# A change to a kernel

A Trainium2 kernel in raw Bass. Each change is traced through the code before it is run; then its result is given, and at the end why.

## The inputs

From the reference program:

~~~python
D_MODEL = 1024
BATCH = 1
SEQ = 256
DEPTH = 1
D_MIX = D_MODEL
SC_WIDTH = D_MIX // 4
SC_GROUPS = 4
SC_KERNEL = 3
GDN_WIDTH = D_MIX // 2
GDN_HEADS = 4
GDN_HEAD_DIM = GDN_WIDTH // GDN_HEADS
GDN_CONV = 4
GDN_CHUNK = 64
SB_WIDTH = D_MIX - SC_WIDTH - GDN_WIDTH
SB_HEADS = 4
SB_HEAD_DIM = SB_WIDTH // SB_HEADS
SB_BLOCK = 128
D_FF = 256 * ((8 * D_MODEL // 3 + 255) // 256)
FFN_CONV = 3
NORM_EPS = 1e-6
SPLIT_SIZES = (SC_WIDTH, SC_WIDTH, SC_WIDTH,
               GDN_WIDTH, GDN_WIDTH, GDN_WIDTH, GDN_WIDTH, GDN_HEADS, GDN_HEADS,
               SB_WIDTH, SB_WIDTH, SB_WIDTH)
D_IN_PROJ = 3 * SC_WIDTH + 4 * GDN_WIDTH + 2 * GDN_HEADS + 3 * SB_WIDTH
HEAD_DIM = 64
N_DIFF_HEADS = D_MODEL // 256
DIFF_WIDTH = N_DIFF_HEADS * 2 * HEAD_DIM
N_NAT_HEADS = D_MODEL // 128
NAT_WIDTH = N_NAT_HEADS * HEAD_DIM
MIX_WIDTH = DIFF_WIDTH + NAT_WIDTH
GRID_W = 64
NAT_KH_MAX = 8
NAT_KW = 16
Q_BLOCK = 128
N_EXPERTS = 32
TOP_K = 4
D_FF_EXPERT = D_MODEL
MOE_BLOCK = 128
def setup_inputs(seed=0):
    out = dict(first_inputs(seed))
    for name, value in second_inputs(seed + 1).items():
        if name != "x":
            out[name + "_2"] = value
    return out
def setup_inputs(seed=0):
    import zlib
    import numpy as np
    out = dict(_drawn_inputs(seed))
    spreads = {}
    factors = {'g_post_mix_2': 2.681,
     'lam_k2_2': 8.0,
     'g_subln_2': 2.942,
     'nat_rpb_2': 5.052,
     'g_post_ffn_2': 8.0,
     'b1_2': 8.0,
     'b2_2': 8.0}
    for name, (base, spread) in spreads.items():
        noise = np.random.default_rng([zlib.crc32(name.encode()), seed]).standard_normal(out[name].shape)
        drawn = base * np.exp(spread * noise) if base else spread * noise
        out[name] = __import__('jax').numpy.asarray(drawn.astype(out[name].dtype))
    for name, factor in factors.items():
        out[name] = (out[name] * factor).astype(out[name].dtype)
    return out
~~~

## The kernel

This version passes the check below. Parts that the changes do not touch are left out, as marked.

~~~python
from contextlib import ExitStack
import numpy as np
import concourse.bass as bass
from concourse import mybir
F32 = mybir.dt.float32
I32 = mybir.dt.int32
BF16 = mybir.dt.bfloat16
F32R = mybir.dt.float32r
ALU = mybir.AluOpType
ACT = mybir.ActivationFunctionType
AX_X = mybir.AxisListType.X
P = 128
D = 1024
L = 256
KC = D // P
T = L // P
DFF = 2816
# ... lines 18 to 21 left out
NE = 32
# ... lines 23 to 26 left out
NPIECE = 4096
PIN, PADA, PMO, PUP, PDN, PIN2, POUT = 7, 12, 2, 11, 6, 6, 2
FIRST = dict(inp=0)
# ... lines 30 to 36 left out
NSLOT1, NLOW, NSLOT = 4, 8, 9
# ... lines 38 to 51 left out
NVEC = _at
def first_block_and_moe(nc, consts, vecs, stream, bada, rows, natb, w1, w2, b1, b2, x, out):
    ctx = ExitStack()
    with ctx:
# ... lines 56 to 60 left out
        flat = ctx.enter_context(nc.psum_tensor("acc", [P, 8 * 512], F32))
        sems = {}
        def S(name):
            if name not in sems:
                sems[name] = ctx.enter_context(nc.semaphore(name))
            return sems[name]
# ... lines 67 to 84 left out
        def at(off, n):
            assert off >= LOW or off + n <= LOW
            return low[:, off:off + n] if off < LOW else high_part[:, off - LOW:off - LOW + n]
# ... lines 88 to 91 left out
        ring = three(at(0, NLOW * NPIECE), NLOW)
        WORK = NSLOT1 * NPIECE
# ... lines 94 to 96 left out
        HT = three(at(base + 4096, 2048), KC)
        YT = three(at(base + 6144, 2048), KC)
        CST, VEC = base + 8192, base + 8192 + NCONST
        BC = VEC + NVEC
        EX = BC + 3072
        assert TOTAL - EX >= 5632 + 150
        WFIN, G1B, G2B = (at(BC + 1024 * i, 1024) for i in range(3))
        def const(name):
            o, w = CO[name]
            return at(CST + o, w)
        def vec(name):
            o, w = VO[name]
            return at(VEC + o, w)
        ident, ones, before, after = const("ident"), const("ones"), const("before"), const("after")
        upto, same = const("upto"), const("same")
        level = three(const("level"), 6)
        def W(i, n=1024):
            return at(WORK + 1024 * i, n)
# ... lines 115 to 127 left out
        MODC = small(32)
        GW1, GW2 = small(8), small(8)
# ... lines 130 to 132 left out
        KT, QT, VT, GZ, ABC, BBC, EG, DT, MLT, ATM, XI, XIT, KB, KD, VB, WT = (W(i) for i in range(16))
# ... lines 134 to 138 left out
        SB1 = at(base + 4096, 768)
        SB2 = at(base + 4096 + 768, 768)
        MODR = at(base + 2048, 1536)
        SCREP = at(base + 4096 + 1536, 256)
# ... lines 143 to 149 stand in the diff
        DO = W(13)
        DSQ = W(14)
        DRS = W(15)
        def r32(name, off, n):
            return nc.alloc_sbuf_tensor_at(name, [P, n], F32R, offset=mem_at + 4 * off)[:, :]
        HI = [r32(f"w_hi{i}", WORK + 8192 + NPIECE * i, NPIECE) for i in range(2)]
        LO = [r32(f"w_lo{s}", NPIECE * s, NPIECE) for s in range(NSLOT1)]
        XHI, XLO = three(r32("x_hi", base + 6144, 2048), KC), three(r32("x_lo", base + 4096, 2048), KC)
        GTHI, GTLO = r32("gt_hi", WORK, 22 * L), r32("gt_lo", EX, 22 * L)
        WAB = [r32("ab_hi", EX, 64), r32("ab_lo", EX + 64, 64)]
        SPLIT = [n for part, count in (("inp", PIN), ("up", PUP), ("dn", PDN), ("in2", PIN2))
                 for n in range(FIRST[part], FIRST[part] + count)]
# ... lines 162 to 170 stand in the diff
            return at(tmp[0] - n, n)
        LG, MASK, EE, GATE, PM = (three(temp(64), T) for _ in range(5))
# ... lines 173 to 177 left out
        B2 = at(tmp[0], 1024)
        GLU, LIN, SIG, HID, AT = (temp(256) for _ in range(5))
# ... lines 180 to 185 left out
        slot_base = [len([n for n in range(NSTREAM) if n % NSLOT1 == s]) if s < NSLOT1 else 0 for s in range(NSLOT)]
        ESTEP = 3
        EPIECES = 6 * ESTEP
        NTURN = NE // ESTEP
        assert EPIECES % NSLOT == 0
# ... lines 191 to 196 stand in the diff
            eng.wait_ge(S(f"slot{n % NSLOT1}_loaded"), 16 * taken(n))
            return ring[:, n % NSLOT1, :]
        def used(n):
            for part, one, ends in (("out", "out_k", "out_done"), ("in2", "proj2", None), ("dn", "down_k", "down_done"),
                                    ("up", "up", None), ("mo", "mo_k", "mo_done"), ("ada", "ada", None), ("inp", "proj", None)):
                if n >= FIRST[part]:
                    j = n - FIRST[part]
                    if part in ("inp", "in2"):
                        return S(one), 2 * j + 2
                    if part == "ada":
                        return S(one), j // 4 + 1
                    if part == "up":
                        return S(one), j + 1
                    last = {"mo": PMO, "dn": PDN, "out": POUT}[part] - 1
                    return (S(ends), 4) if j == last else (S(one), j + 1)
        @block.sync
        def _(sp):
            sp.dma_start(at(base, 2048), x).then_inc(S("x_in"), 16)
            sp.dma_start(at(CST, NCONST), consts).then_inc(S("const_in"), 16)
            sp.dma_start(at(VEC, NVEC), vecs).then_inc(S("vec_in"), 16)
            def load(n):
                if n >= NSLOT1:
                    sp.wait_ge(*used(n - NSLOT1))
                sp.dma_start(ring[:, n % NSLOT1, :], stream[n]).then_inc(S(f"slot{n % NSLOT1}_loaded"), 16)
            for n in range(FIRST["ada"]):
                load(n)
            sp.dma_start(at(BC, 3072), rows).then_inc(S("rows_in"), 16)
            sp.wait_ge(S("xT"), 4)
# ... lines 225 to 236 stand in the diff
                sp.dma_start(slot_of(n), src.rearrange("a p n -> (a p) n"))\
                  .then_inc(S(f"slot{n % NSLOT}_loaded"), 16)
            early = [s for s in range(NSLOT1) if (s - NSTREAM) % NSLOT1 < NSLOT1 - POUT]
            for n in early + list(range(NSLOT1, NLOW)) + [s for s in range(NSLOT1) if s not in early]:
                if n < NSLOT1:
                    sp.wait_ge(*used(NSTREAM - NSLOT1 + (n - NSTREAM) % NSLOT1))
                elif n == NSLOT1:
                    sp.wait_ge(*step("y_diff"))
# ... lines 245 to 251 stand in the diff
            with sp.Fori(0, NTURN) as i:
                for j in range(EPIECES):
                    sp.wait_ge(S("wused"), EPIECES * i + j + 1)
                    expert_piece(i, NSLOT + j)
            for n in range(NSLOT + NTURN * EPIECES, NE * 6):
                sp.wait_ge(S("wused"), n - NSLOT + 1)
                expert_piece(0, n)
            for t in range(T):
                sp.wait_ge(S("x5"), t + 1)
                sp.dma_start(out[:, 1024 * t:1024 * t + 1024], X[:, t, :]).then_inc(S("stored"), 16)
            sp.wait_ge(S("stored"), 32)
        def pe_norm(i):
            pe = nc.tensor
            pe.wait_ge(S("xn"), T * i)
            if i == 1:
                pe.wait_ge(S("const_in"), 16)
            for k in range(KC):
                for t in range(T):
                    o = 512 * (k // 2) + 256 * (k % 2) + 128 * t
                    last = nc.tensor.transpose(flat[:, o:o + 128], XN[:, t, 128 * k:128 * k + 128], ident)
# ... lines 272 to 279 stand in the diff
                for t in range(T):
                    for h in range(2):
                        last = nc.tensor.matmul(bank(first_bank + 2 * t + h), lhs[:, k, 128 * t:128 * t + 128],
                                                wp[:, 1024 * (k % 4) + 512 * h:1024 * (k % 4) + 512 * h + 512],
                                                start=(k == 0), stop=(k == nk - 1))
                        if k == nk - 1:
                            last.then_inc(S(done), 1)
                if k % 4 == 3 and k < nk - 1:
                    last.then_inc(S(done.replace("done", "k")), 1)
        def split_columns(i, slot, hi, regions, norm=None):
            first = [len(regions) == 2 or j % 2 == 0 for j in range(len(regions))]
            wh, wl = three(hi, KC), three(slot, KC)
            xh, xl = XHI, XLO
            def one(o, cols, t, w, x, **flags):
                if t is None:
                    return nc.tensor.matmul(o, w[:, k, cols], x[:, k, :], **flags)
                return nc.tensor.matmul(o, x[:, k, 128 * t:128 * t + 128], w[:, k, cols], **flags)
            nc.tensor.wait_ge(S("hi_ready"), i + 1)
# ... lines 298 to 304 stand in the diff
            nc.tensor.wait_ge(S("lo_ready"), i + 1)
            lasts = []
            for o, cols, t in regions:
                for k in range(KC):
                    last = one(o, cols, t, wl, xh, start=False, stop=(k == KC - 1), skip_group_check=True)
                lasts.append(last)
            return lasts
        def conv_free(eng, g):
            if g < 6:
                eng.wait_ge(S("gconv_done"), g + 1)
            elif g < 9:
                eng.wait_ge(S("proj_act"), g - 5)
            elif g == 9:
                eng.wait_ge(*step("sc_prod"))
            else:
                eng.wait_ge(S("proj_act"), g - 6)
        @block.tensor
        def _(pe):
            mm = nc.tensor.matmul
            pe_norm(1)
            for j in range(PIN):
                regions = []
# ... lines 327 to 535 left out
            pe.wait_ge(S("gtb_in"), 2)
            pe.wait_ge(*step("y_sc"))
            pe.wait_ge(*step("y_gdn"))
            pe_rows(FIRST["mo"], KC, YT, "mo_done")
            pe_norm(2)
            def up(j, i, slot, hi, norm=None):
                o = 512 * (4 + 2 * (j % 2))
                regions = [(flat[:, o + 256 * c:o + 256 * c + 256], slice(128 * c, 128 * c + 128), None) for c in range(4)]
                split_columns(i, slot, hi, regions, norm)[-1].then_inc(S("up"), 1)
            i0 = SPLIT.index(FIRST["up"])
            for j in range(UPEEL):
                if j >= 2:
                    pe.wait_ge(S("fconv_done"), 2 * (j - 1))
                up(j, i0 + j, LO[(FIRST["up"] + j) % NSLOT1], HI[(i0 + j) % 2], norm=2 if j == 0 else None)
            with pe.Fori(0, (PUP - UPEEL) // NSLOT1) as i:
# ... lines 551 to 563 stand in the diff
                        for g in (gh, gl):
                            for h in range(2):
                                o = 1024 * (k % 4) + 512 * h
                                last = mm(bank(2 * t + h), g[:, k, 128 * t:128 * t + 128], wh[:, o:o + 512],
                                          start=(k == 0 and g is gh), stop=False)
                last.then_inc(S("hi_used"), 1)
                pe.wait_ge(S("lo_ready"), i + 1)
                for t in range(T):
                    for h in range(2):
                        for k in ks:
                            o = 1024 * (k % 4) + 512 * h
                            last = mm(bank(2 * t + h), gh[:, k, 128 * t:128 * t + 128], wl[:, o:o + 512],
                                      start=False, stop=(k == 2 * PUP - 1))
                        if j == PDN - 1:
                            last.then_inc(S("down_done"), 1)
# ... lines 579 to 581 left out
            for j in range(PIN2):
                n = FIRST["in2"] + j
                i = SPLIT.index(n)
                regions = []
# ... lines 586 to 595 left out
                lasts[len(lasts) // 2 - 1].then_inc(S("proj2"), 1)
                lasts[-1].then_inc(S("proj2"), 1)
# ... lines 598 to 678 left out
            for i, a in enumerate((PM, GATE)):
# ... lines 680 to 690 left out
                o = 2048 + 128 + NPMAX * t
                last = mm(flat[:, o:o + NPMAX], GTT[0:32, 128 * t:128 * t + 128], OH[0:32], start=True, stop=True)
# ... lines 693 to 699 stand in the diff
                       start=True, stop=False, skip_group_check=True)
            def gather():
# ... lines 702 to 749 left out
            def one_pass(p, loaded, release):
# ... lines 751 to 767 left out
                last.then_inc(S("at"), 1)
# ... lines 769 to 779 left out
            def expert(i, j):
                def loaded(r):
                    n = 6 * j + r
                    s = n % NSLOT
                    pe.wait_ge(S(f"slot{s}_loaded"), 16 * (EPIECES // NSLOT) * i + 16 * (slot_base[s] + n // NSLOT + 1))
                    return slot_of(n)
                first = pe.value_load(passes[0:1, bass.ds(ESTEP * i + j, 1)], min_val=0, max_val=NPMAX - 1)
                more = pe.value_load(passes[0:1, bass.ds(ESTEP * i + j + NE, 1)], min_val=0, max_val=L // CAP - 1)
# ... lines 788 to 794 left out
            for j in range(NE - NTURN * ESTEP):
                expert(NTURN, j)
            n_passes = pe.value_load(passes[0:1, 64:65], min_val=NE, max_val=NPMAX - 1)
            pe.wait_ge(S("y_in"), n_passes + 1)
            pe.wait_ge(S("sgt_in"), n_passes + 1)
# ... lines 800 to 831 stand in the diff
                n[0] += 1
                ins.then_inc(S(name), 1)
                eng.wait_ge(S(name), n[0])
            return link
        def act_square(i):
            a = nc.scalar
            if i == 1:
                a.wait_ge(S("x_in"), 16)
            else:
# ... lines 841 to 879 stand in the diff
            v.reciprocal(mean, mean).then_inc(S("rinv"), 1)
# ... lines 881 to 906 stand in the diff
                    for c in range(2):
                        ch = 2 * pp + c
# ... lines 909 to 914 stand in the diff
            for j in range(3):
# ... lines 916 to 921 stand in the diff
            f(SCB, bank(2), ACT.Copy).then_inc(S("proj_act"), 1)
            a.wait_ge(S("proj"), 12)
            f(SBQ, bank(3), ACT.Copy, scale=0.125).then_inc(S("proj_act"), 1)
            a.wait_ge(S("proj"), 13)
            f(SBK, bank(0), ACT.Copy).then_inc(S("proj_act"), 1)
            a.wait_ge(S("proj"), 14)
            f(SBV, bank(1), ACT.Copy).then_inc(S("proj_act"), 1)
            link(f(silc, vec("c"), ACT.Silu))
            a.wait_ge(S("gu"), 3)
            link(f(v8, v8, ACT.Exp, scale=-1.0))
            f(v8, v8, ACT.Ln, bias=1.0).then_inc(S("gl"), 1)
            f(ea4, vec("alog"), ACT.Exp).then_inc(S("gl"), 1)
            f(e8, e8, ACT.Exp, scale=-1.0).then_inc(S("gl"), 1)
# ... lines 935 to 940 left out
            f(OT, OT, ACT.Sqrt, scale=1.0 / P).then_inc(S("l2s"), 1)
# ... lines 942 to 950 left out
            for m in range(M8):
                last = f(KD[:, 128 * m:128 * m + 128], flat[:, 3072 + 128 * m:3072 + 128 * m + 128], ACT.Copy,
                         scale=EGL[:, m:m + 1])
            last.then_inc(S("krow_in"), 1)
            for l in range(6):
# ... lines 956 to 958 left out
                f(YL[:, 0:512], bank(0), ACT.Copy).then_inc(S("yl_act"), 1)
            a.wait_ge(*step("w"))
            f(WT, bank(2, 2), ACT.Copy).then_inc(*signal("wt_in"))
            for n in range(1, NCH):
                a.wait_ge(S("qs"), n)
                o3 = OS.rearrange("p (h c) -> p h c", h=NH)[:, :, 64 * n:64 * n + 64]
                f(o3, flat[:, 2560:2816].rearrange("p (h c) -> p h c", h=NH), ACT.Copy).then_inc(S("os"), 1)
# ... lines 966 to 969 left out
            for hp in range(2):
# ... lines 971 to 975 left out
                link(f(SB1, SB1, ACT.Exp, scale=-1.0))
                f(SB1, SB1, ACT.Ln, bias=1.0).then_inc(S("sb_ln"), 1)
                a.wait_ge(S("sb_lb"), hp + 1)
                f(SB2, SB2, ACT.Exp).then_inc(S("sb_exp"), 1)
                a.wait_ge(S("sb_o"), hp + 1)
# ... lines 981 to 987 stand in the diff
                o = 2048 + 1024 * (j % 2)
                uc = (UC, UC2)[j % 2]
                if j >= 2:
                    a.wait_ge(S("gt"), j - 1)
                for c in range(4):
# ... lines 993 to 1007 stand in the diff
            a.wait_ge(*step("lams"))
            f(lam2[:, 2:4], flat[:, 0:2], ACT.Exp).then_inc(*signal("elam"))
            def probs(u):
                s = three(SC[u % 2], T)
                a.wait_ge(S("nmax"), u + 1)
                for t in range(T):
                    last = f(s[:, t, :], s[:, t, :], ACT.Exp, bias=nmx[:, 2 * (u % 2) + t:2 * (u % 2) + t + 1],
                             accum_out=sme[:, 2 * (u % 2) + t:2 * (u % 2) + t + 1])
                    last.then_inc(S("probs"), 1)
            def evac(v):
# ... lines 1018 to 1020 left out
                f(PT[v % 2], bank(2 + v % 2), ACT.Copy).then_inc(S("pt"), 1)
# ... lines 1022 to 1032 left out
            f(DO, bank(4, 2), ACT.Copy).then_inc(*signal("do"))
            f(YT[:, 4:8, :], three(bank(6, 2), 4), ACT.Copy).then_inc(*signal("y_nat"))
# ... lines 1035 to 1041 left out
            a.wait_ge(S("rinv"), NORMS.index("m") + 1)
# ... lines 1043 to 1047 left out
            f(H2R[:, 1, :], bank(2, 2), ACT.Copy).then_inc(S("h2r_in"), 1)
            a.wait_ge(S("h"), 1)
            f(XG.rearrange("p a b -> p (a b)"), flat[:, 3584:3840], ACT.Copy).then_inc(S("xg"), 1)
            a.wait_ge(*step("cum_in"))
            n_passes = a.value_load(passes[0:1, 64:65], min_val=NE, max_val=NPMAX - 1)
            with a.Fori(0, n_passes) as p:
                a.wait_ge(S("glu"), p + 1)
                f(SIG, GLU, ACT.Sigmoid, scale=1.702).then_inc(S("sig"), 1)
                a.wait_ge(S("sgtp"), p + 1)
                a.wait_ge(S("scat"), p + 1)
                f(SGT, flat[:, 3584:3840], ACT.Copy).then_inc(S("sgt_in"), 1)
                a.wait_ge(S("at"), p + 1)
                f(AT, flat[:, 2560:2816], ACT.Copy).then_inc(S("at_in"), 1)
                a.wait_ge(S("h"), p + 2)
                f(XG.rearrange("p a b -> p (a b)"), flat[:, 3584:3840], ACT.Copy).then_inc(S("xg"), 1)
                a.wait_ge(S("w2"), p + 1)
                f(YS, flat[:, 3072:3328], ACT.Copy).then_inc(S("y_in"), 1)
# ... lines 1065 to 1069 left out
            a.wait_ge(S("rinv"), NORMS.index("e") + 1)
            f(rstd, mean, ACT.Sqrt).then_inc(S("rstd"), 1)
        @block.vector
        def _(v):
# ... lines 1074 to 1088 stand in the diff
                    for tap in (2, 1, 0):
                        sh = 3 - tap
                        for c in range(2):
                            ch = 2 * pp + c
                            o = 512 * (g % 4) + 256 * c
                            d = dst[:, L * ch + sh:L * ch + L]
                            last = stt(d, flat[:, o:o + 256 - sh], gconv[:, 4 * j + ch, tap:tap + 1], d, ALU.mult, ALU.add)
                            if tap:
# ... lines 1097 to 1104 stand in the diff
            ab = flat[:, 2048:2064].rearrange("p (t c) -> p t c", t=T)
            v.wait_ge(*step("ab_done"))
            link(tt(three(u8, T), ab[:, :, 0:4], vec("dtb").unsqueeze(1).broadcast_to([P, T, 4]), ALU.add))
            link(v.tensor_copy(three(e8, T), ab[:, :, 4:8]))
# ... lines 1109 to 1112 left out
            stt(three(A8, T), three(u8, T), -1.0, ea4.unsqueeze(1).broadcast_to([P, T, 4]), ALU.mult, ALU.mult).then_inc(*signal("a8"))
# ... lines 1114 to 1116 left out
            v.tensor_copy(three(ABC, M8), A8.unsqueeze(2).broadcast_to([P, M8, P])).then_inc(S("abc"), 1)
            v.tensor_copy(three(BBC, M8), BET.unsqueeze(2).broadcast_to([P, M8, P])).then_inc(S("abc"), 1)
            v.wait_ge(S("act_chain"), 1)
            v.wait_ge(S("proj"), 14)
            v.tensor_copy(three(SCREP, KC), silc.unsqueeze(2).broadcast_to([P, KC, 32])).then_inc(*signal("screp"))
# ... lines 1122 to 1126 left out
            for i in range(2):
# ... lines 1128 to 1131 left out
                if i == 0:
# ... lines 1133 to 1136 left out
                    tt(EGL, GLAST, GCOL, ALU.subtract).then_inc(*signal("egl_d"))
# ... lines 1138 to 1158 left out
            tt(three(ATM, M8), three(ATM, M8), upto.unsqueeze(1).broadcast_to([P, M8, P]), ALU.mult).then_inc(*signal("atm"))
# ... lines 1160 to 1175 left out
            def cross(l):
                tt(three(CL, M8), three(MLT, M8), level[:, l, :].unsqueeze(1).broadcast_to([P, M8, P]), ALU.mult).then_inc(S("cl"), 1)
# ... lines 1178 to 1195 left out
            for tap in (2, 1, 0):
                sh = 2 - tap
# ... lines 1198 to 1247 left out
            for hp in range(2):
# ... lines 1249 to 1258 left out
                if hp == 0:
                    v.wait_ge(*step("modc"))
                    link(v.tensor_copy(MODC, flat[:, 3584:3616]))
                    link(stt(GW1, MODC[:, 8:16], 1.0, vec("pre_mix"), ALU.add, ALU.mult))
                    link(stt(GW2, MODC[:, 24:32], 1.0, vec("pre_ffn"), ALU.add, ALU.mult))
# ... lines 1264 to 1267 left out
            def residual(done, signal, n):
                for t in range(T):
                    for h in range(2):
                        v.wait_ge(S(done), 2 * t + h + 1)
                        last = tt(X[:, t, 512 * h:512 * h + 512], X[:, t, 512 * h:512 * h + 512], bank(2 * t + h), ALU.add)
# ... lines 1273 to 1285 stand in the diff
                    sh = 2 - tap
                    for c in range(4):
                        last = stt(uc[:, 256 * c + sh:256 * c + 256], flat[:, o + 256 * c:o + 256 * c + 256 - sh],
# ... lines 1289 to 1300 stand in the diff
            v.reciprocal(mean, mean).then_inc(S("rinv"), 1)
            v.wait_ge(S("rstd"), NORMS.index("f") + 1)
            for t in range(T):
# ... lines 1304 to 1313 stand in the diff
            link(tt(nlam, lam2[:, 3:4], lam2[:, 2:3], ALU.subtract))
            ts(nlam, nlam, -0.2, None, ALU.add).then_inc(*signal("nlam"))
            v.wait_ge(*step("nlam"))
            def softmax(u):
# ... lines 1318 to 1325 left out
                if u < 8:
                    slope = 2.0 ** (-8.0 * (u // 2 + 1) / NH)
                    stt(s, const("dist"), -slope, z, ALU.mult, ALU.add).then_inc(S("sc_in"), 1)
                else:
                    v.wait_ge(S("window"), 1)
                    tt(s, NB[:, 512 * (u - 8):512 * (u - 8) + 512], z, ALU.add).then_inc(S("sc_in"), 1)
# ... lines 1332 to 1364 left out
            link(ts(DO, DO, vec("subln"), 1.0 - 0.2, ALU.mult, ALU.mult))
            v.wait_ge(*step("drstd"))
            tt(YT[:, 0:4, :], three(DO, NH), three(DRS, NH), ALU.mult).then_inc(*signal("y_diff"))
            def gated(which, ready, gate, signal):
                v.wait_ge(S("ssq"), SQUARES[which])
                s4 = ssq.rearrange("p (t h) -> p t h", t=T)
                link(tt(mean.unsqueeze(2), s4[:, :, 0:1], s4[:, :, 1:2], ALU.add))
                link(ts(mean, mean, 1.0 / D, EPS, ALU.mult, ALU.add))
                v.reciprocal(mean, mean).then_inc(S("rinv"), 1)
                v.wait_ge(S("rstd"), NORMS.index(which) + 1)
                for t in range(T):
                    for h in range(2):
                        hs = slice(512 * h, 512 * h + 512)
                        link(stt(XN[:, t, hs], bank(2 * t + h), rstd[:, t:t + 1], gate[:, hs], ALU.mult, ALU.mult))
# ... lines 1379 to 1386 stand in the diff
            link(tt(LG, three(flat[:, 2048:2112], T), vec("brt").unsqueeze(1).broadcast_to([P, T, NE]), ALU.add))
            link(v.tensor_copy(LX[:, :, 0:32], LG))
# ... lines 1389 to 1394 left out
            tt(EE, LG, V8[:, :, 0:1].broadcast_to([P, T, NE]), ALU.subtract).then_inc(*signal("lgs"))
# ... lines 1396 to 1400 left out
            tt(GATE, EE, GSUM.unsqueeze(2).broadcast_to([P, T, NE]), ALU.mult).then_inc(S("gate"), 1)
# ... lines 1402 to 1434 left out
            slot = const("slot")
# ... lines 1436 to 1439 left out
            def select_gated(p):
                v.tensor_copy(OHB[0:3 * NE, :], OH[0:3 * NE, bass.ds(p, 1)].broadcast_to([3 * NE, CAP])).then_inc(S("ohb"), 1)
# ... lines 1442 to 1497 left out
def _layout(inputs):
# ... lines 1499 to 1501 left out
    vec = np.zeros((P, NVEC), np.float32)
# ... lines 1503 to 1532 left out
    up = g["w_ffn_up"][0].reshape(D, 2, PUP, 256).transpose(0, 2, 1, 3).reshape(D, 2 * DFF)
# ... lines 1534 to 1544 left out
    nb = g["nat_rpb_2"][0][:, dr[:, None, :, None], dc[None, :, None, :]].reshape(8, T, P, L)
    w1 = g["w1_2"][0].reshape(NE, 4, 2, P, 4, 256, 2).transpose(0, 1, 3, 2, 4, 6, 5).reshape(NE * 4, P, NPIECE)
    w2 = g["w2_2"][0].reshape(NE, 2, 4, P, 1024).transpose(0, 1, 3, 2, 4).reshape(NE * 2, P, NPIECE)
    b1 = g["b1_2"][0].reshape(NE, 4, 256, 2).transpose(0, 1, 3, 2).reshape(NE, 2048)
# ... lines 1549 to 1566 left out
~~~

## The check

Each version is built for the chip and then run in the instruction-level simulator with its race detector on. The run must end, and the outputs must be finite and agree with the reference within bounds. A version can fail by a data race, a semaphore race, a deadlock, NaN or inf, wrong values, a read of memory that it has not written, or a refusal by the build. The simulator fills memory that was never written with NaN and refuses most reads of bytes that still belong to an earlier tile.

## Change 1, to the kernel above

~~~diff
--- before.py
+++ after.py
@@ -143,7 +143,7 @@
         UC = W(6)
         UC2 = W(7)
         DQ, DK, NQ, NK, DV, NV = (W(i) for i in range(6))
-        NB = W(6, 4096)
+        NB = at(EX, 4096)
         SC = [W(10, 512), at(WORK + 10240 + 512, 512)]
         PA = [W(11, 512), at(WORK + 11 * 1024 + 512, 512)]
         PT = [W(12, 512), at(WORK + 12 * 1024 + 512, 512)]
@@ -162,9 +162,10 @@
         def slot_of(n):
             s = n % NSLOT
             return ring[:, s, :] if s < NLOW else at(base + 4096, NPIECE)
-        B1P = at(EX, 1024).bitcast(BF16)
-        B1 = at(EX + 2048, 2048)
-        tmp = [EX + 1024, EX + 5632]
+        B1P = at(EX + 4608, 1024).bitcast(BF16)
+        B1 = W(6, 2048)
+        B1PARTS = 5
+        tmp = [EX, EX + 4608]
         def temp(n):
             tmp[0] += n
             assert tmp[0] <= tmp[1]
@@ -191,6 +192,7 @@
         block = ctx.enter_context(nc.Block())
         def taken(n, slots=NSLOT1):
             return n // slots + 1
+        IN_ORDER, X_ORDER = (0, 1, 2, 3), (0, 2, 1, 3)
         UPEEL = 3
         assert (FIRST["up"] + UPEEL) % NSLOT1 == 0 and (PUP - UPEEL) % NSLOT1 == 0
         def piece(eng, n):
@@ -225,12 +227,13 @@
             sp.dma_start(MODR, bada).then_inc(S("bada_in"), 16)
             for n in range(FIRST["ada"], FIRST["in2"] + 4):
                 load(n)
+            sp.wait_ge(S("down_done"), 4)
+            sp.dma_start(NB, natb).then_inc(S("natb_in"), 16)
+            sp.wait_ge(S("gt"), PUP)
+            for part in range(3):
+                sp.dma_start(B1[NE * part:NE * part + NE, :], b1).then_inc(S("b1_in"), 16)
             for n in range(FIRST["in2"] + 4, NSTREAM):
                 load(n)
-            sp.wait_ge(S("proj2"), 2 * PIN2)
-            sp.dma_start(NB, natb).then_inc(S("natb_in"), 16)
-            for part in range(3):
-                sp.dma_start(B1[NE * part:NE * part + NE, :], b1).then_inc(S("b1_in"), 16)
             def expert_piece(i, n):
                 e, r = divmod(n, 6)
                 src = w1[bass.ds(4 * ESTEP * i + 4 * e + r, 1)] if r < 4 else w2[bass.ds(2 * ESTEP * i + 2 * e + r - 4, 1)]
@@ -245,7 +248,7 @@
                     sp.wait_ge(*step("y_nat"))
                 expert_piece(0, n)
             sp.wait_ge(S("x4"), T)
-            sp.wait_ge(S("b1_parts"), 7)
+            sp.wait_ge(S("b1_parts"), B1PARTS)
             sp.dma_start(B2[0:NE, :], b2).then_inc(S("b_in"), 16)
             sp.wait_ge(S("h2r"), T)
             expert_piece(0, NLOW)
@@ -272,8 +275,8 @@
                 if k % 2:
                     last.then_inc(S("xT"), 1)
         def hT_ready(pe, i):
-            pe.wait_ge(S("hT_dve"), 2 * i)
-            pe.wait_ge(S("hT_act"), 2 * i)
+            pe.wait_ge(S("hT_dve"), 2 * (i - 2))
+            pe.wait_ge(S("hT_act"), 2 * (i - 2))
         def pe_rows(n0, nk, lhs, done, first_bank=0):
             for k in range(nk):
                 wp = piece(nc.tensor, n0 + k // 4)
@@ -298,7 +301,7 @@
             for j, (o, cols, t) in enumerate(regions):
                 for k in range(KC):
                     if norm is not None and j == 0 and k % 2 == 0:
-                        nc.tensor.wait_ge(S("x_split"), 4 * (norm - 1) + k // 2 + 1)
+                        nc.tensor.wait_ge(S("x_split"), 4 * (norm - 1) + (X_ORDER if norm == 3 else IN_ORDER)[k // 2] + 1)
                     one(o, cols, t, wh, xh, start=(k == 0 and first[j]), stop=False, skip_group_check=True)
                     last = one(o, cols, t, wh, xl, start=False, stop=False, skip_group_check=True)
             last.then_inc(S("hi_used"), 1)
@@ -551,13 +554,13 @@
                 for j in range(UPEEL, UPEEL + NSLOT1):
                     pe.wait_ge(S("fconv_done"), 8 * i + 2 * (j - 1))
                     up(j, NSLOT1 * i + i0 + j, LO[(FIRST["up"] + j) % NSLOT1], HI[(i0 + j) % 2])
-            pe.wait_ge(S("gt"), PUP)
             gh, gl = three(GTHI, 22), three(GTLO, 22)
             for j in range(PDN):
                 n = FIRST["dn"] + j
                 i = SPLIT.index(n)
                 wh, wl = HI[i % 2], LO[n % NSLOT1]
                 ks = range(4 * j, min(4 * j + 4, 2 * PUP))
+                pe.wait_ge(S("gt"), min(2 * j + 2, PUP))
                 pe.wait_ge(S("hi_ready"), i + 1)
                 for k in ks:
                     for t in range(T):
@@ -693,7 +696,7 @@
             last.then_inc(*signal("pp"))
             pe.wait_ge(S("h2r_in"), 2)
             pe.wait_ge(S("b_in"), 16)
-            pe.wait_ge(S("b1_parts"), 7)
+            pe.wait_ge(S("b1_parts"), B1PARTS)
             for t in range(T):
                 for h in range(2):
                     mm(bank(2 * t + h), GTT[0:32, 128 * t:128 * t + 128], B2[0:32, 512 * h:512 * h + 512],
@@ -800,32 +803,6 @@
             scatter((0, 2), "scat_a")
             pe.wait_ge(S("scat_a"), n_passes + 1)
             scatter((1, 3), "scat")
-        @block.gpsimd
-        def _(g):
-            for i, n in enumerate(SPLIT):
-                slot = ring[:, n % NSLOT1, :]
-                g.wait_ge(S("hi_ready"), i + 1)
-                g.tensor_tensor(LO[n % NSLOT1], slot, HI[i % 2].bitcast(F32), ALU.subtract).then_inc(S("lo_ready"), 1)
-            nb = NB.rearrange("p (r w) -> p r w", w=64)
-            g.wait_ge(S("const_in"), 16)
-            g.wait_ge(S("natb_in"), 16)
-            g.tensor_tensor(nb, nb, const("window").unsqueeze(1).broadcast_to([P, 64, 64]), ALU.add).then_inc(S("window"), 1)
-            g.wait_ge(S("b1_in"), 48)
-            done = 0
-            def part(out, a, b=None):
-                nonlocal done
-                if b is None:
-                    g.tensor_copy(out, a).then_inc(S("b1_parts"), 1)
-                else:
-                    g.tensor_tensor(out, a, b, ALU.subtract).then_inc(S("b1_parts"), 1)
-                done += 1
-                g.wait_ge(S("b1_parts"), done)
-            blocks = [slice(NE * i, NE * i + NE) for i in range(3)]
-            part(B1P[0:3 * NE, :], B1[0:3 * NE, :])
-            for i in (1, 2):
-                for r in blocks[i:]:
-                    part(B1[r, :], B1[r, :], B1P[r, :])
-                    part(B1P[r, :], B1[r, :])
         def linked(eng, name):
             n = [0]
             def link(ins):
@@ -841,39 +818,44 @@
                 a.wait_ge(S(f"x{i}"), T)
             for t in range(T):
                 a.activation(XN[:, t, :], X[:, t, :], ACT.Square, accum_out=ssq[:, t:t + 1]).then_inc(S("ssq"), 1)
-        def act_norm(i, scale, shift=None):
+        def act_rstd(i):
             a = nc.scalar
             act_square(i)
             a.wait_ge(S("rinv"), NORMS.index(i) + 1)
             a.activation(rstd, mean, ACT.Sqrt).then_inc(S("rstd"), 1)
             a.wait_ge(S("vec_in"), 16)
+        def act_x_hi(i, scale):
+            a = nc.scalar
+            act_rstd(i)
+            for b in range(4):
+                a.wait_ge(S("xT"), 4 * (i - 1) + b + 1)
+                for k in (2 * b, 2 * b + 1):
+                    last = a.activation(XHI[:, k, :], flat[:, 256 * k:256 * k + 256], ACT.Copy, scale=scale[:, k:k + 1])
+                last.then_inc(S("x_hi"), 1)
+        def act_norm(i, scale, shift):
+            a = nc.scalar
+            act_rstd(i)
             for b in (1, 3):
                 a.wait_ge(S("xT"), 4 * (i - 1) + b + 1)
                 for k in (2 * b, 2 * b + 1):
-                    sh = 0.0 if shift is None else shift[:, k:k + 1]
                     last = a.activation(HT[:, k, :], flat[:, 256 * k:256 * k + 256], ACT.Identity,
-                                        bias=sh, scale=scale[:, k:k + 1])
+                                        bias=shift[:, k:k + 1], scale=scale[:, k:k + 1])
                 last.then_inc(S("hT_act"), 1)
-        def high(out, x):
-            return nc.vector.tensor_copy(out, x)
-        def split_hi(i):
-            v, n = nc.vector, SPLIT[i]
-            slot = piece(v, n)
+        def w_hi(eng, i):
+            n = SPLIT[i]
+            slot = piece(eng, n)
             if i >= 2:
-                v.wait_ge(S("hi_used"), i - 1)
-                v.wait_ge(S("lo_ready"), i - 1)
-            high(HI[i % 2], slot).then_inc(S("hi_ready"), 1)
-        def split_x(link, norm):
-            v = nc.vector
-            for b in range(4):
-                if b % 2:
-                    v.wait_ge(S("hT_act"), 2 * (norm - 1) + b // 2 + 1)
-                else:
-                    v.wait_ge(S("hT_dve"), 2 * (norm - 1) + b // 2 + 1)
-                x, hi = HT[:, 2 * b:2 * b + 2, :], XHI[:, 2 * b:2 * b + 2, :]
-                link(high(hi, x))
-                v.tensor_tensor(XLO[:, 2 * b:2 * b + 2, :], x, hi.bitcast(F32), ALU.subtract).then_inc(S("x_split"), 1)
-        def dve_norm(link, i, scale, shift=None, meanwhile=()):
+                eng.wait_ge(S("hi_used"), i - 1)
+                eng.wait_ge(S("lo_ready"), i - 1)
+            if eng is nc.vector:
+                eng.tensor_copy(HI[i % 2], slot).then_inc(S("hi_ready"), 1)
+            else:
+                eng.activation(HI[i % 2], slot, ACT.Copy).then_inc(S("hi_ready"), 1)
+        def w_lo(i):
+            v, s = nc.vector, SPLIT[i] % NSLOT1
+            v.wait_ge(S("hi_ready"), i + 1)
+            v.tensor_tensor(LO[s], ring[:, s, :], HI[i % 2].bitcast(F32), ALU.subtract).then_inc(S("lo_ready"), 1)
+        def dve_rstd(link, i):
             v = nc.vector
             v.wait_ge(S("ssq"), SQUARES[i])
             link(v.tensor_scalar(mean, ssq[:, 0:2], 1.0 / D, EPS, ALU.mult, ALU.add))
@@ -881,26 +863,42 @@
             v.wait_ge(S("rstd"), NORMS.index(i) + 1)
             for t in range(T):
                 v.tensor_scalar(XN[:, t, :], X[:, t, :], rstd[:, t:t + 1], None, ALU.mult).then_inc(S("xn"), 1)
-            for j in meanwhile:
-                split_hi(j)
-            v.wait_ge(S("vec_in"), 16)
+        def dve_x_lo(i, scale):
+            v = nc.vector
+            for b in range(4):
+                v.wait_ge(S("x_hi"), 4 * (i - 1) + b + 1)
+                for k in (2 * b, 2 * b + 1):
+                    last = v.scalar_tensor_tensor(XLO[:, k, :], flat[:, 256 * k:256 * k + 256], scale[:, k:k + 1],
+                                                  XHI[:, k, :].bitcast(F32), ALU.mult, ALU.subtract)
+                last.then_inc(S("x_split"), 1)
+        def dve_hT(i, scale, shift):
+            v = nc.vector
             for b in (0, 2):
                 v.wait_ge(S("xT"), 4 * (i - 1) + b + 1)
                 for k in (2 * b, 2 * b + 1):
-                    if shift is None:
-                        last = v.tensor_scalar(HT[:, k, :], flat[:, 256 * k:256 * k + 256], scale[:, k:k + 1], None, ALU.mult)
-                    else:
-                        last = v.tensor_scalar(HT[:, k, :], flat[:, 256 * k:256 * k + 256], scale[:, k:k + 1],
-                                               shift[:, k:k + 1], ALU.mult, ALU.add)
+                    last = v.tensor_scalar(HT[:, k, :], flat[:, 256 * k:256 * k + 256], scale[:, k:k + 1],
+                                           shift[:, k:k + 1], ALU.mult, ALU.add)
                 last.then_inc(S("hT_dve"), 1)
+        def split_hT(link, i):
+            v = nc.vector
+            for b in (0, 2, 1, 3):
+                if b % 2:
+                    v.wait_ge(S("hT_act"), 2 * (i - 3) + b // 2 + 1)
+                else:
+                    v.wait_ge(S("hT_dve"), 2 * (i - 3) + b // 2 + 1)
+                x, hi = HT[:, 2 * b:2 * b + 2, :], XHI[:, 2 * b:2 * b + 2, :]
+                link(v.tensor_copy(hi, x))
+                v.tensor_tensor(XLO[:, 2 * b:2 * b + 2, :], x, hi.bitcast(F32), ALU.subtract).then_inc(S("x_split"), 1)
         @block.scalar
         def _(a):
             link = linked(a, "act_chain")
             f = a.activation
-            act_norm(1, vec("norm_mix"))
+            act_x_hi(1, vec("norm_mix"))
+            w_hi(a, 1)
             gconv = three(vec("gconv"), 12)
             for j in range(3):
                 dst = (KT, QT, VT)[j]
+                w_hi(a, j + 2)
                 for pp in range(2):
                     g = 2 * j + pp
                     a.wait_ge(S("proj"), g + 1)
@@ -909,6 +907,7 @@
                         last = f(dst[:, L * ch:L * ch + L], flat[:, 512 * (g % 4) + 256 * c:512 * (g % 4) + 256 * c + 256],
                                  ACT.Copy, scale=gconv[:, 4 * j + ch, 3:4])
                     last.then_inc(S("gconv_first"), 1)
+            w_hi(a, 5)
             for g in (6, 7):
                 a.wait_ge(S("proj"), g + 1)
                 f(GZ[:, 512 * (g - 6):512 * (g - 6) + 512], bank(g % 4), ACT.Silu).then_inc(S("proj_act"), 1)
@@ -916,6 +915,7 @@
                 dst = (KT, QT, VT)[j]
                 a.wait_ge(S("gconv_done"), 2 * j + 2)
                 f(dst, dst, ACT.Silu).then_inc(S("gsilu"), 1)
+            w_hi(a, 6)
             a.wait_ge(S("proj"), 9)
             f(SCP, bank(0), ACT.Copy).then_inc(S("proj_act"), 1)
             a.wait_ge(S("proj"), 11)
@@ -981,7 +981,9 @@
                 f(YT[:, 6 + hp, :], flat[:, 3072 + 256 * hp:3072 + 256 * hp + 256], ACT.Copy).then_inc(S("sb_y"), 1)
             a.wait_ge(S("sb_y"), 2)
             a.wait_ge(S("gtb_in"), 2)
-            act_norm(2, vec("norm_ffn"))
+            act_x_hi(2, vec("norm_ffn"))
+            i_up = SPLIT.index(FIRST["up"])
+            w_hi(a, i_up + 1)
             fc3 = three(vec("fconv"), PUP)
             for j in range(PUP):
                 a.wait_ge(S("up"), j + 1)
@@ -993,15 +995,22 @@
                     last = f(uc[:, 256 * c:256 * c + 256], flat[:, o + 256 * c:o + 256 * c + 256], ACT.Copy,
                              scale=fc3[:, j, 3 * c + 2:3 * c + 3])
                 last.then_inc(S("fconv_first"), 1)
+                w_hi(a, i_up + j + 2)
                 a.wait_ge(S("fconv_done"), 2 * j + 2)
                 f(uc[:, 0:512], uc[:, 0:512], ACT.Silu).then_inc(S("usilu"), 1)
+            for j in range(2, PDN + 1):
+                w_hi(a, SPLIT.index(FIRST["dn"]) + j)
             a.wait_ge(S("xf"), T)
             for t in range(T):
                 f(XN[:, t, :], X[:, t, :], ACT.Square, accum_out=ssq[:, t:t + 1]).then_inc(S("ssq"), 1)
             a.wait_ge(S("rinv"), NORMS.index("f") + 1)
             f(rstd, mean, ACT.Sqrt).then_inc(S("rstd"), 1)
             act_norm(3, GW1, MODC[:, 0:8])
+            i_in2 = SPLIT.index(FIRST["in2"])
+            w_hi(a, i_in2 + 1)
             for g in range(12):
+                if g % 2 == 0 and g // 2 + 2 < PIN2:
+                    w_hi(a, i_in2 + g // 2 + 2)
                 a.wait_ge(S("proj2"), g + 1)
                 dst = (DQ, DK, NQ, NK, DV, NV)[g // 2][:, 512 * (g % 2):512 * (g % 2) + 512]
                 f(dst, bank(4 + g % 4), ACT.Copy, scale=0.125 if g // 2 in (0, 2) else 1.0).then_inc(S("proj2_in"), 1)
@@ -1074,15 +1083,16 @@
             link = linked(v, "dve_chain")
             tt, ts, stt = v.tensor_tensor, v.tensor_scalar, v.scalar_tensor_tensor
             v.wait_ge(S("vec_in"), 16)
-            link(high(WAB[0], vec("ab")))
+            link(v.tensor_copy(WAB[0], vec("ab")))
             tt(WAB[1], vec("ab"), WAB[0].bitcast(F32), ALU.subtract).then_inc(S("wab"), 2)
-            dve_norm(link, 1, vec("norm_mix"), meanwhile=(0,))
-            split_x(link, 1)
-            split_hi(1)
+            dve_rstd(link, 1)
+            w_hi(v, 0)
+            dve_x_lo(1, vec("norm_mix"))
+            w_lo(0)
+            w_lo(1)
             gconv = three(vec("gconv"), 12)
             for j in range(3):
                 dst = (KT, QT, VT)[j]
-                split_hi(j + 2)
                 for pp in range(2):
                     g = 2 * j + pp
                     v.wait_ge(S("gconv_first"), g + 1)
@@ -1097,8 +1107,9 @@
                                 link(last)
                     last.then_inc(S("gconv_done"), 1)
                     v.wait_ge(S("gconv_done"), g + 1)
-            split_hi(5)
-            split_hi(6)
+                w_lo(j + 2)
+            w_lo(5)
+            w_lo(6)
             v.wait_ge(S("proj"), 10)
             v.wait_ge(S("proj_act"), 3)
             tt(SCP, bank(1), SCP, ALU.mult).then_inc(*signal("sc_prod"))
@@ -1273,13 +1284,14 @@
                     last.then_inc(S(signal), 1)
             residual("mo_done", "x2", 1)
             i_up = SPLIT.index(FIRST["up"])
-            dve_norm(link, 2, vec("norm_ffn"), meanwhile=(i_up,))
-            split_x(link, 2)
-            split_hi(i_up + 1)
+            dve_rstd(link, 2)
+            w_hi(v, i_up)
+            dve_x_lo(2, vec("norm_ffn"))
+            w_lo(i_up)
+            w_lo(i_up + 1)
             fc3 = three(vec("fconv"), PUP)
             for j in range(PUP):
                 uc = (UC, UC2)[j % 2]
-                split_hi(i_up + j + 2)
                 v.wait_ge(S("fconv_first"), j + 1)
                 o = 2048 + 1024 * (j % 2)
                 for tap in (1, 0):
@@ -1289,12 +1301,13 @@
                                    fc3[:, j, 3 * c + tap:3 * c + tap + 1], uc[:, 256 * c + sh:256 * c + 256], ALU.mult, ALU.add)
                     last.then_inc(S("fconv_done"), 1)
                     v.wait_ge(S("fconv_done"), 2 * j + 2 - tap)
+                w_lo(i_up + j + 2)
                 v.wait_ge(S("usilu"), j + 1)
                 link(tt(uc[:, 0:512], uc[:, 0:512], uc[:, 512:1024], ALU.mult))
-                link(high(GTHI[:, 512 * j:512 * j + 512], uc[:, 0:512]))
+                link(v.tensor_copy(GTHI[:, 512 * j:512 * j + 512], uc[:, 0:512]))
                 tt(GTLO[:, 512 * j:512 * j + 512], uc[:, 0:512], GTHI[:, 512 * j:512 * j + 512].bitcast(F32), ALU.subtract).then_inc(S("gt"), 1)
             for j in range(2, PDN + 1):
-                split_hi(SPLIT.index(FIRST["dn"]) + j)
+                w_lo(SPLIT.index(FIRST["dn"]) + j)
             residual("down_done", "xf", 2)
             v.wait_ge(S("ssq"), SQUARES["f"])
             link(ts(mean, ssq[:, 0:2], 1.0 / D, EPS, ALU.mult, ALU.add))
@@ -1304,10 +1317,25 @@
                 stt(X[:, t, :], X[:, t, :], rstd[:, t:t + 1], WFIN, ALU.mult, ALU.mult).then_inc(S("x3"), 1)
             v.wait_ge(S("x3"), T)
             i_in2 = SPLIT.index(FIRST["in2"])
-            dve_norm(link, 3, GW1, MODC[:, 0:8], meanwhile=(i_in2 + 1,))
-            split_x(link, 3)
-            for j in range(2, PIN2):
-                split_hi(i_in2 + j)
+            dve_rstd(link, 3)
+            dve_hT(3, GW1, MODC[:, 0:8])
+            split_hT(link, 3)
+            w_lo(i_in2 + 1)
+            w_lo(i_in2 + 2)
+            w_lo(i_in2 + 3)
+            nb = NB.rearrange("p (r w) -> p r w", w=64)
+            v.wait_ge(S("natb_in"), 16)
+            tt(nb, nb, const("window").unsqueeze(1).broadcast_to([P, 64, 64]), ALU.add).then_inc(S("window"), 1)
+            w_lo(i_in2 + 4)
+            v.wait_ge(S("b1_in"), 48)
+            v.tensor_copy(B1P[0:3 * NE, :], B1[0:3 * NE, :]).then_inc(S("b1_parts"), 1)
+            v.wait_ge(S("b1_parts"), 1)
+            for i, n in ((1, 2 * NE), (2, NE)):
+                tt(B1[0:n, :], B1[0:n, :], B1P[0:n, :], ALU.subtract).then_inc(S("b1_parts"), 1)
+                v.wait_ge(S("b1_parts"), 2 * i)
+                v.tensor_copy(B1P[0:n, :], B1[0:n, :]).then_inc(S("b1_parts"), 1)
+                v.wait_ge(S("b1_parts"), 2 * i + 1)
+            w_lo(i_in2 + 5)
             lam = vec("lam")
             tt(lam2[0:64, 0:2], lam[0:64, 0:2], lam[0:64, 2:4], ALU.mult).then_inc(*signal("lamp"))
             v.wait_ge(*step("elam"))
@@ -1379,8 +1407,8 @@
                     tt(X[:, t, :], X[:, t, :], XN[:, t, :], ALU.add).then_inc(S(signal), 1)
             gated("m", None, G1B, "x4")
             v.wait_ge(S("x4"), T)
-            dve_norm(link, 4, GW2, MODC[:, 16:24])
-            v.wait_ge(S("b1_parts"), 7)
+            dve_rstd(link, 4)
+            dve_hT(4, GW2, MODC[:, 16:24])
             v.memset(IR[:, :, 4:8], -3.0e38)
             link(v.memset(LX[:, :, 32:36], -3.0e38))
             v.wait_ge(*step("lg"))
~~~

### Trace

1. Hunks in order.
- NB goes from W(6..9) to EX..EX+4096. B1P goes to EX+4608..5632, B1 to W(6..7), and the temporaries to EX..EX+4608.
- `IN_ORDER, X_ORDER` are added.
- SP loads `natb` after `down_done` 4 and `b1` after `gt` PUP.
- `b1_parts` target falls from 7 to 5.
- `hT_ready` counts from norm 3, and `x_split` waits are reordered for norm 3.
- The PE down loop waits on `gt` per piece.
- The gpsimd block is removed; its low parts, window add and b1 split go to DVE.
- Norms 1 and 2 write XHI (ACT) and XLO (DVE) straight from PSUM; the new semaphore is `x_hi`.
- `w_hi` runs on ACT for most pieces and on DVE for pieces 0 and `i_up`, both raising `hi_ready`. `w_lo` on DVE raises `lo_ready`.

2. Does NB at EX collide? GTLO spans EX..EX+5632, and PE's last read precedes `down_done` 4, which SP waits for. The temporaries and B2 share EX. B2's load waits `x4`, raised by DVE after its NB reads, and the printed temporaries come after norm 4. B1P starts at EX+4608, past both NB and the temporaries' limit. Closed on the printed lines.

3. B1 at W(6..7) is WORK+6144..8192. GTHI ends at WORK+5632 and HI[0] starts at WORK+8192. UC and UC2 share the space, but `gt` 11 follows their last read. Expert slot 5 covers W(4..7), and its load follows `y_diff`, raised by DVE after `v.wait_ge(S("b1_parts"), 5)`. Closed.

4. b1 split: the first copy gives 1. i=1, n=64 gives 2 and 3; i=2, n=32 gives 4 and 5. B1PARTS = 5 agrees. Rows 64..96 hold the high part, 32..64 the middle and 0..32 the last; all three copies start equal. The sum is unchanged, since `OH[0:3 * NE]` selects all three blocks.

5. SP order: `wait_ge(S("down_done"), 4)` follows loads up to in2+3, so all down pieces are already issued. in2+3 already waits on `used(in2-1)` = `down_done` 4. The tail loads in2+4 and in2+5 need proj2 of pieces 0 and 1, which need only earlier loads. No cycle.

6. Norm waits: in norm 3 DVE visits blocks 0, 2, 1, 3 and raises `x_split` to 9, 10, 11, 12. PE's block 1 waits 8+2+1 = 11 and block 2 waits 10, correct. `hT_act` and `hT_dve` reach 2 after norm 3 and 4 after norm 4; `hT_ready` at 4 waits 2*(4-2) = 4.

7. PSUM in norms 1 and 2: ACT reads bank b, raises `x_hi`, then DVE reads bank b while ACT is on b+1. Different banks do not collide. Norm 2's projection writes bank 4 upward. For norm 1, region 0 is expected in bank 0 from `flat[:, 512 * (g % 4) + 256 * c]`; its region lines are left out. Bank 0 is free at `x_split` 1, and later regions follow all four blocks.

8. Can the hand-over deadlock? `w_hi(a,2)` needs `hi_used` 1 and `lo_ready` 1, from PE's first piece and `w_lo(0)`. `w_hi(a,4)` needs `lo_ready` 3, `w_lo(2)` after DVE's j=0, whose `gconv_first` 1 and 2 ACT has already raised. `w_hi(a,6)` needs `lo_ready` 5 after DVE j=2; `gconv_first` 6 was raised earlier. In the up loop, `w_hi(a, i_up+j+2)` needs `w_lo(i_up+j)`, done two trips before; at j=10 it serves down piece 1. In in2, g=4 serves in2+4 with `hi_used` in2+3, and `proj2_in` has 4. No cycle.

9. Down pieces: j=0 reads k 0..3, hence gt 2; j=2 reads 8..11, hence gt 6; j=5 reads 20 and 21, hence gt 11. `min(2*j+2, PUP)` covers each. Banks 0..3 are not used by the up pieces, so starting early is safe.

10. `hi_ready` formerly had one incrementing engine, DVE. Is the order between DVE's piece 0 and ACT's piece 1 held? DVE runs `dve_rstd(link, 1)`, raising `xn` 1 and 2, then `w_hi(v, 0)`, which waits slot0_loaded, copies to HI[0] and raises `hi_ready`. ACT runs `act_x_hi(1, ...)`, then `w_hi(a, 1)`.

11. ACT's waits before that increment are `x_in`, `rinv`, `vec_in`, `xT` 1..4 and slot1_loaded. `xT` comes from PE transposes released by `xn` 2, which DVE raises before `w_hi(v, 0)`. In `w_hi` the guard `if i >= 2` skips `hi_used` and `lo_ready` at i=1. So nothing ACT has waited for follows DVE's copy of piece 0, and the two increments are unordered.

12. Which waits can mistake them? PE: `nc.tensor.wait_ge(S("hi_ready"), i + 1)` with i=0 asks for 1. If slot 0 lands late, or DVE's copy of 4096 elements is slow, ACT's increment for HI[1] meets it. Does the data survive? PE then waits `x_split` 1, raised by DVE after `w_hi(v, 0)` on its in-order queue, so HI[0] is in fact written before the first matmul. DVE's own `w_lo(0)` also waits for 1, and that too can be met by ACT's increment. There it matters more: it is the wait meant to certify HI[0], and the Trainium skill's VectorE page warns that a same-engine read after write is not safe by queue order alone. DVE's eight x_lo instructions stand between, so stale data is unlikely, but the semaphore no longer names its producer.

13. The same happens at norm 2 with i_up = 7. DVE's `w_hi(v, 7)` should make count 8, while ACT's `w_hi(a, 8)` waits only for its slot's load and for `hi_used` 7 and `lo_ready` 7, the last two from pieces up to 6. PE's wait for `hi_ready` 8 can be met by ACT's increment. For in2 all `w_hi` are on ACT, so no third case arises.

14. Remaining legality: ACT Copy into F32R and DVE `scalar_tensor_tensor` with one PSUM input and one SBUF input are both allowed. DVE's const read for `window` follows `const_in` through PE's wait and `xT`, `x_hi`. Nothing else is wrong.

15. Weighing: buffers, counts and deadlocks close. What stands is `hi_ready`, raised by two engines with no order between them while waits at 1 and 8 expect one particular increment. Ordinary timing would give the right values, but a detector that checks what may meet a wait should report it at the first piece. The forecast is a semaphore race. The doubt is whether the detector objects when later waits protect the data.

Verdict before the run: it fails with a semaphore race (chance of passing: 27 in 100).

### Result

The version failed with a semaphore race.

~~~text
SemaphoreRace: Activation (I-4937) increments semaphore 138:hi_ready from 1 to 2 and is not ordered after DVE (I-5497)'s wait for it >= 1, which can be met by DVE (I-5483) (incremented it to 1) and also by this update: on hardware the wait may pass after either.
~~~

## Trying a fix

Steps 10 to 13 found it: I-5483 is DVE's `w_hi(v, 0)`, I-5497 the wait in `w_lo(0)`, I-4937 ACT's `w_hi(a, 1)`. The ACT branch must await the `i` earlier increments, which cures the same slip at pieces 7 and 8.

~~~diff
--- before.py
+++ after.py
@@ -851,4 +851,5 @@
                 eng.tensor_copy(HI[i % 2], slot).then_inc(S("hi_ready"), 1)
             else:
+                eng.wait_ge(S("hi_ready"), i)
                 eng.activation(HI[i % 2], slot, ACT.Copy).then_inc(S("hi_ready"), 1)
         def w_lo(i):
~~~

Each ACT increment now follows all `i` increments before it, so it cannot stand in for a counted one. DVE's increment at piece 7 already follows ACT's seventh, through `w_lo(6)`. The pieces run in order without gaps, and DVE's pieces 0 and 7 need nothing that ACT does after the new wait, so no cycle arises. The remaining risk is a second fault in the moved buffers or left-out readers, hidden until now. Chance of passing: 84 in 100.

The patched version passed the check.

The run confirms that the one added wait cures the race under the detector, and shows no second fault; the patched version was not run on a chip. No run tested piece 8 alone. "ACT's seventh" is false: the count's seventh increment is ACT's sixth. DVE's piece 7 does need ACT's pieces 1 to 6, but these wait for nothing from piece 7 on, so there is still no cycle. The wait stands before the copy, so ACT's copies of pieces 1 and 8 no longer overlap DVE's before them.

## Why change 1 failed

An increment that a `>=` wait did not count is safe if it is ordered after that wait or after the increments counted; this settled rule decides the case. Before the change DVE alone raised the counter, in `split_hi`. Harm on a chip is unclear: eight `dve_x_lo` instructions precede the read, and the Trainium skill's VectorE page measured that one intervening DVE op removed stale reads, without guaranteeing it.

The trace in hindsight. Steps 10 to 12 decided it, and they hold. The result settles step 15's doubt only in part: the wait named is DVE's, where queue order and eight instructions, not a later wait, guard the data; whether the detector would also object to PE's wait, whose data `x_split` 1 guards, is not shown, though by the rule that wait races too. Step 13's second case was not run by itself, but the patched version orders it too. Step 7, and step 12's use of `x_split` 1 on PE, rest on the left-out region lines for the first pieces; step 12's "in fact written" rests on DVE queue order alone. Step 5 leaves out the two `out` loads, which wait for `proj2` 6 and 8 and close as well.

To carry over. When work that raises one counting semaphore is split between two engines, check for each wait whether the other engine's next increment is ordered after that wait or after the increments it counts; if not, add that order or give each engine its own counter, even where the data happen to be guarded otherwise.
